# Bidirectional gated recurrence, neighborhood attention, output projection and layer norm

A Trainium2 kernel in Tile, and a series of changes to it. Each change is traced through the code, then its result is given.

The kernel normalizes and transposes the input, splits operands into a high and a low part, and projects them on the TensorEngine. Eight recurrent heads run per half of the sequence in `hgrn`: each of two 512-column groups builds state updates, a `diagonal` part in `pb` and a `level` part in `pa`, which `masked` merges into `pm`. Neighborhood attention runs in `natten_woven`: `scores` computes softmax shares into rotating `pbuf` tiles, `turned` transposes them through `pt` banks, and `sums` multiplies them by `V` into `po`. `weave` interleaves these generators with dense projection matmuls, while `tc.manual_schedule` holds the TensorEngine to code order. Outside `startup`, the other engines are ordered mainly by tile dependencies and by the slots of each tag, which go out in the order of first writes.

## The inputs

The reference program's inputs, by name, type and shape:

~~~text
x: float32 [1, 2048, 1024]
c: float32 [1, 1024]
ada_w: float32 [1, 1024, 3072]
ada_b: float32 [1, 3072]
w_in: float32 [1, 1024, 9216]
lb_logits: float32 [2, 1, 1024]
hg_norm_g: float32 [1, 128]
rpb: float32 [1, 16, 15, 31]
w_out: float32 [1, 2048, 1024]
ln_g: float32 [1, 1024]
ln_b: float32 [1, 1024]
~~~

## The kernel

This version passes the check below. Parts that the changes do not touch are left out, as marked.

~~~python
import math
from contextlib import ExitStack, contextmanager
from itertools import chain
import concourse.bass as bass
import concourse.tile as tile
from concourse import mybir
from concourse.masks import make_identity
from concourse._compat import with_exitstack
F32 = mybir.dt.float32
F32R = mybir.dt.float32r
U32 = mybir.dt.uint32
AF = mybir.ActivationFunctionType
ALU = mybir.AluOpType
PSUM = bass.MemoryType.PSUM
D = 1024
SEQ = 2048
P = 128
KT = D // P
HALF = 1024
GRP = 512
NHEAD = 8
NPAIR = 8
GW = 64
BIG = -1.0e30
ECAP = 1.0e18
ALPHA = 2.0 ** 0.25
LN_EPS = 1e-5
PRI = 1500
RMS_EPS = 1e-6
KS = (0, 8, 24, 32)
WR = 4
AHEAD = 10
@with_exitstack
def body(ctx: ExitStack, tc: tile.TileContext, t):
# ... lines 35 to 38 left out
    cp = ctx.enter_context(tc.tile_pool(name="cp", bufs=1))
    pp = ctx.enter_context(tc.tile_pool(name="pp", bufs=2, space=PSUM))
    main = ctx.enter_context(ExitStack())
    hp = main.enter_context(tc.tile_pool(name="hp", bufs=1))
    wp = main.enter_context(tc.tile_pool(name="wp", bufs=2))
    sh = main.enter_context(tc.tile_pool(name="sh", bufs=2))
    cur = {}
    @contextmanager
    def psum_phase(name, psb, pmap={}):
        with tc.tile_pool(name="p" + name, bufs=1, space=PSUM, reuse_waits="tile") as q:
            cur.update(psum=q, ps=psb, map=pmap)
            yield
    @contextmanager
    def phase(name, bufs, smap={}):
        with tc.tile_pool(name=name, bufs=1, reuse_waits="tile") as p:
            cur.update(pool=p, bufs=bufs, smap=smap)
            yield
    def dram(name, shape, dt=F32):
        if name in t:
            return t[name]
        return nc.dram_tensor(name, shape, dt, kind="Internal").ap()
# ... lines 60 to 75 left out
    def nm(s):
        cnt[0] += 1
        return f"{s}_{cnt[0]}"
    def tl(tag, dt=F32, shape=None):
        if tag in cur["smap"]:
            tag = cur["smap"][tag]
            return sh.tile([P, 512], dt, tag=tag, name=nm(tag), bufs=SH[tag])
        return cur["pool"].tile([P, 512] if shape is None else shape, dt, tag=tag, name=nm(tag), bufs=cur["bufs"].get(tag, 1))
    def short(dt=F32):
        return tl("s", dt)
    def ps(tag="mx"):
        if tag == "pj":
            return pp.tile([P, 512], F32, tag=tag, name=nm("pj"))
        tag = cur["map"].get(tag, tag)
        return cur["psum"].tile([P, 512], F32, tag=tag, name=nm("ps"), bufs=cur["ps"][tag])
    act.preload_act_table_set("natural_log_exp_and_others")
    ident = cp.tile([P, P], F32, name="ident")
    make_identity(nc, ident)
    ones = cp.tile([P, P], F32R, name="ones")
    pool.memset(ones.bitcast(F32), 1.0)
    eps_ln = cp.tile([P, 1], F32, name="eps_ln")
    pool.memset(eps_ln, LN_EPS)
    eps_rms = cp.tile([P, 1], F32, name="eps_rms")
    pool.memset(eps_rms, RMS_EPS)
    adab = cp.tile([P, 24], F32, name="adab")
    adab1 = cp.tile([P, KT], F32, name="adab1")
    shift = cp.tile([P, KT], F32, name="shift")
    scale1 = cp.tile([P, KT], F32, name="scale1")
    gatec = cp.tile([P, KT], F32, name="gatec")
    mod = {}
    def pinned(ins):
        return tc.keep_in_program_order(ins)
    def mod_silu():
        c8, r = (cp.tile([P, KT], F32, name=n) for n in ("c8", "c8r"))
# ... lines 110 to 122 left out
    def mod_load(k):
        mod["w", k] = tl("ada", shape=[P, 2 * D])
        dma(mod["w", k], t["ada_m"][k])
    def mod_sum(k):
        for s, (dst, bias) in enumerate(((shift, adab), (scale1, adab1))):
            w, c = mod["w", k][:, s * D:(s + 1) * D], slice(k, k + 1)
            dve.tensor_tensor_reduce(w, w, mod["c"], scale=1.0, scalar=bias[:, c], op0=ALU.mult, op1=ALU.add, accum_out=dst[:, c])
    gsum = cp.tile([P, KT], F32, name="gsum")
# ... lines 131 to 146 left out
    def rstd_of(dst, var):
        n = dst.shape[1]
        v = cp.tile([P, n], F32, tag=f"rs_v{n}", name=nm("v"), bufs=2)
        dve.tensor_scalar(v, var, 1.0, LN_EPS, op0=ALU.mult, op1=ALU.add)
        l = cp.tile([P, n], F32, tag=f"rs_l{n}", name=nm("l"), bufs=2)
# ... lines 152 to 166 left out
    def x_stat(mv, xs, i, pin=lambda x: x):
        st = cp.tile([P, 2, 6], F32, tag="bnst", name=nm("bnst"), bufs=4)
        for a in range(2):
            pin(dve.bn_stats(st[:, a, :], xs[i][a]))
        dve.bn_aggr(mv[:, i, :], st)
    def x_rates(mv):
        r = cp.tile([P, 4], F32, tag="xr", name=nm("xr"), bufs=2)
        rstd_of(r, mv[:, :, 1])
        b = cp.tile([P, 4], F32, tag="xb", name=nm("xb"), bufs=2)
        dve.scalar_tensor_tensor(b, mv[:, :, 0], -1.0, r, op0=ALU.mult, op1=ALU.mult)
        return mv, r, b
    def x_mv():
        return cp.tile([P, 4, 2], F32, tag="xmv", name=nm("xmv"), bufs=2)
    def x_stats(xs, pin=lambda x: x):
        mv = x_mv()
        for i in range(4):
            x_stat(mv, xs, i, pin)
        return x_rates(mv)
    def x_scale(xs, how, a, on_act=2, rows=range(4)):
        mv, r, b = how
        for i in rows:
            if i < on_act:
                act.activation(xs[i][a], xs[i][a], AF.Identity, scale=r[:, i:i + 1], bias=b[:, i:i + 1])
            else:
                dve.tensor_scalar(xs[i][a], xs[i][a], mv[:, i, 0:1], r[:, i:i + 1], op0=ALU.subtract, op1=ALU.mult)
    def h_turn(xs, k):
        pt = ps("pt")
        for i in range(4):
            pe.transpose(pt[:, i * P:(i + 1) * P], xs[i][k // 4][:, (k % 4) * P:(k % 4 + 1) * P], ident)
        return pt
    def h_high(pt, k, hi, early=False):
        tmp = short()
        act.activation(tmp, pt, AF.Identity, scale=scale1[:, k:k + 1], bias=shift[:, k:k + 1])
# ... lines 200 to 204 left out
    def h_piece(xs, k, hi, lo):
        tmp = h_high(h_turn(xs, k), k, hi)
        dve.tensor_tensor(lo, tmp, hi, op=ALU.subtract)
    hts = {}
    def h_alloc():
        for g in range(2):
            for k in range(KT):
                for s in range(2):
                    hts[g, k, s] = hp.tile([P, GRP], F32R, tag=f"h{g}_{k}_{s}", name=nm("h"))
    def load_split(src, nb, alloc=None, pri=PRI, raws=None):
        his, los = [], []
        with tc.high_priority(offset=pri):
            for i in range(nb):
                raw = raws() if raws else wp.tile([P, 512], F32, tag="wraw", name=nm("wr"), bufs=WR)
# ... lines 219 to 221 left out
                else:
                    hi = wp.tile([P, 512], F32R, tag="whi", name=nm("wh"), bufs=4)
                    lo = wp.tile([P, 512], F32R, tag="wlo", name=nm("wl"), bufs=4)
# ... lines 225 to 229 left out
    def proj_mm(pz, his, los, g, k):
        wh = his[k // 4][:, (k % 4) * P:(k % 4 + 1) * P]
        wl = los[k // 4][:, (k % 4) * P:(k % 4 + 1) * P]
        for n, (a, b) in enumerate(((wh, hts[g, k, 0]), (wh, hts[g, k, 1]), (wl, hts[g, k, 0]))):
            pe.matmul(pz, a, b, start=(k == 0 and n == 0), stop=(k == KT - 1 and n == 2))
    def vproj(src, dst, half, feed=None, fine=False):
        his, los = feed.take(4) if feed else load_split(lambda i: src[:, i * 512:(i + 1) * 512], 4)
        for t2 in range(2):
# ... lines 238 to 258 left out
    lbt = cp.tile([P, 16], F32, name="lbt")
    l1m = cp.tile([P, 16], F32, name="l1m")
    lg = cp.tile([P, 16], F32, name="lbl")
# ... lines 262 to 269 left out
    normg = cp.tile([P, 1], F32, name="normg")
    sfb, pdb, pd_i, msk = [], [], [0], {}
    def hgrn_init():
        p = cur["pool"]
        msk["mskd"] = p.tile([P, 3, 32], F32, tag="mskd", name="mskd")
        dma(msk["mskd"], t["mskd"])
        for i in range(2):
            b = p.tile([P, 2 * P], F32, tag=f"pdb{i}", name=f"pdb{i}")
            pool.memset(b, 0.0)
            pdb.append(b)
        for u in range(NHEAD):
            sfb.append(p.tile([P, P], F32, tag=f"sfb{u}", name=f"sfb{u}"))
    def sigmoid(e):
        dve.tensor_scalar_min(e, e, ECAP)
        act.activation(e, e, AF.Ln, bias=1.0)
        act.activation(e, e, AF.Exp, scale=-1.0)
    def rms_out(u, g, o_sb, sg, tok):
        sq = tl("t")
        act.activation(sq, o_sb, AF.Square)
        sh_ = tl("rh", F32R)
        dve.tensor_copy(sh_, sq)
        sl_ = tl("rl", F32R)
        dve.tensor_tensor(sl_, sq, sh_, op=ALU.subtract)
        yield
        pss = ps("ss")
        pe.matmul(pss, ones, sh_, start=True, stop=False)
        pe.matmul(pss, ones, sl_, start=False, stop=True)
        r = tl("t")
        act.activation(r, pss, AF.Ln, scale=1.0 / 128.0, bias=eps_rms)
        act.activation(r, r, AF.Exp, scale=-0.5)
        dve.tensor_mul(r, r, o_sb)
        yv = tl("t")
        dve.tensor_tensor(yv, r, sg, op=ALU.mult)
        dma(yT[u][:, tok:tok + 512], yv)
    def v4(tl, b):
        return tl.rearrange("p (n c) -> p n c", c=b)
    HCOL = (("f", 2048), ("b", 3072), ("q", 0), ("i", 1024), ("g", 4096))
    KUS = 0.68
    def hgrn_dense(u, half, bygroup=False, reload=None, feed=None):
        st = {"e": {}, "q": {}, "v": {}, "sg": {}}
        def out(n, g, pz):
# ... lines 311 to 353 left out
    HTOT = 2 * len(HCOL) * KT * KUS
    def hgrn(u, half, st, tail):
        zs, qs, sgs, vts = st["e"], st["q"], st["sg"], st["v"]
        S = {}
# ... lines 358 to 361 left out
        def rates(d, g):
# ... lines 363 to 365 left out
            L = tl("g")
# ... lines 367 to 380 left out
        def ends(d, g, c, k):
# ... lines 382 to 397 left out
            return de
        def turned(src, tag):
            pk = ps("tr")
            for b in range(4):
                pe.transpose(pk[:, b * P:(b + 1) * P], src[:, b * P:(b + 1) * P], ident)
            ke = tl(tag)
            act.activation(ke, pk, AF.Copy)
            return ke
        def updates(ke, v):
            pu = ps("pu")
            for b in range(4):
                pe.matmul(pu[:, b * P:(b + 1) * P], ke[:, b * P:(b + 1) * P], v[:, b * P:(b + 1) * P], start=True, stop=True)
            return pu
# ... lines 411 to 422 left out
        def diagonal_factors(g, cs, ks):
# ... lines 424 to 436 left out
            return kx, qx
        def diagonal(kx, qx):
            pb = ps("pb")
            for b in range(4):
                for k0, n, dst in ((0, 64, b * 64), (32, 32, 256 + b * 32)):
                    for j in range(4):
                        o = (b * 4 + j) * 64
                        pe.matmul(pb[j * 32:(j + 1) * 32, dst:dst + n], kx[:, o + k0:o + k0 + 32], qx[:, o:o + n],
                                  start=True, stop=True, skip_group_check=True, tile_position=(0, j * 32))
            return pb
        def level_factors(w, g, cs, ks):
            n2 = 512 // (2 * w)
            xq, xk = tl("x"), tl("x")
            cv = {d: cs[d].rearrange("p (n s c) -> p n s c", s=2, c=w) for d in range(2)}
            kv = {d: ks[d].rearrange("p (n s c) -> p n s c", s=2, c=w) for d in range(2)}
            xqv = xq.rearrange("p (n s c) -> p n s c", s=2, c=w)
            xkv = xk.rearrange("p (n s c) -> p n s c", s=2, c=w)
            rf = cv[0][:, :, 0, w - 1:w].to_broadcast([P, n2, w])
            rb = cv[1][:, :, 1, 0:1].to_broadcast([P, n2, w])
            dve.tensor_tensor(xkv[:, :, 0, :], rf, cv[0][:, :, 0, :], op=ALU.subtract)
            dve.tensor_tensor(xqv[:, :, 1, :], cv[0][:, :, 1, :], rf, op=ALU.subtract)
            dve.tensor_tensor(xkv[:, :, 1, :], rb, cv[1][:, :, 1, :], op=ALU.subtract)
            dve.tensor_tensor(xqv[:, :, 0, :], cv[1][:, :, 0, :], rb, op=ALU.subtract)
            act.activation(xk, xk, AF.Exp)
            act.activation(xq, xq, AF.Exp)
            dve.tensor_mul(xkv[:, :, 0, :], xkv[:, :, 0, :], kv[0][:, :, 0, :])
            dve.tensor_mul(xkv[:, :, 1, :], xkv[:, :, 1, :], kv[1][:, :, 1, :])
            dve.tensor_mul(xq, xq, qs[g])
            return xk, xq
        def level(w, pa, xk, xq):
            for b in range(4):
                for s0 in range(0, P, 32):
                    t0 = b * P + (s0 // 64 if w == 32 else 1 - s0 // 64) * 64
                    pe.matmul(pa[s0:s0 + 32, t0:t0 + 64], xk[:, b * P + s0:b * P + s0 + 32], xq[:, t0:t0 + 64],
                              start=True, stop=True, skip_group_check=True, tile_position=(0, s0))
        def masked(pa, pb):
            pm = tl("pm")
            act.activation(pm, pa, AF.Copy)
            pd = pdb[pd_i[0] % 2]
            pd_i[0] += 1
            for m, (o, src) in enumerate(((0, v4(pb[:, 0:256], 64)[:, :, 0:32]), (0, v4(pb[:, 256:384], 32)), (P, v4(pb[:, 0:256], 64)[:, :, 32:64]))):
                dve.copy_predicated(v4(pd[:, o:o + P], 32), msk["mskd"][:, m:m + 1, :].to_broadcast([P, 4, 32]).bitcast(U32), src)
            for j in range(4):
                sl = slice(j * 32, (j + 1) * 32)
                dve.tensor_tensor(v4(pm, P)[sl, :, sl], v4(pd[sl, 0:P], 32), v4(pd[sl, P:2 * P], 32), op=ALU.add)
            return pm
        def outputs(g, v, pm):
            po = ps("po")
            for b in range(4):
                sl = slice(b * P, (b + 1) * P)
# ... lines 487 to 493 left out
        for g in range(2):
# ... lines 495 to 506 left out
            kx, qx = diagonal_factors(g, cs, ks)
            yield 3
            next(tail, None)
            forward_states(g, updates(ke0, v))
            ke1 = turned(de1, "ke")
            yield 3
            next(tail, None)
            pu = updates(ke1, v)
            if g == 0:
                ub = tl("ub")
                act.activation(ub, pu, AF.Copy)
                ubs[g] = ub
            else:
                ubs[g] = pu
            lf = [(w, *level_factors(w, g, cs, ks)) for w in (32, 64)]
            yield 6
            next(tail, None)
            pb = diagonal(kx, qx)
            pa = ps("pa")
            for w, xk, xq in lf:
                level(w, pa, xk, xq)
            pm = masked(pa, pb)
            yield 5
            outputs(g, v, pm)
        for _ in tail:
            pass
        return hgrn_tail(u, half, sgs, ubs, decs, qibs, os_, decb_all)
    HSUM = 54
    def hgrn_tail(u, half, sgs, ubs, decs, qibs, os_, decb_all):
        R = None
        if half == 0:
            ds_ = tl("dsuf", shape=[P, 8])
            pool.memset(ds_[:, 7:8], 1.0)
# ... lines 540 to 542 left out
        for g in (1, 0):
            po = os_[g]
            pend = []
            for b in range(3, -1, -1):
# ... lines 547 to 556 left out
                R = rn
# ... lines 558 to 585 left out
    def bias_fill():
        bigt = tl("big", shape=[P, 448])
        pool.memset(bigt, BIG)
        rows = tint.rearrange("a j q r h k -> (a j q) (r h k)").rearrange("(x y) m -> y x m", y=P)
        src = bigt.rearrange("p (o m) -> p o m", o=1).to_broadcast([P, 3, 448])
        pinned(dma(rows[:, :, 0:448], src))
        pinned(dma(rows[:, :, 960:1408], src))
    def bias_rows():
        rp = cp.tile([120, 62], F32, name="rp")
        for hh in range(2):
            src = t["rpb"][0, hh * 15, 0:1]
            pinned(dma(rp[:, hh * 31:hh * 31 + 31], bass.AP(src.tensor, src.offset, [[930, 8], [31, 15], [1, 31]])))
        return rp
    def bias_tables(rp):
        nbt = tl("nb", shape=[P, 3072])
        pool.memset(nbt, BIG)
        def put(j, i0, i1, kc0, dk, s0, ds):
            n = i1 - i0
            o = j * 1024 + i0 * 64 + kc0
            dst = bass.AP(nbt.tensor, nbt[:, o:o + 1].offset, [[nbt.ap[0][0], 120], [64 + dk, n], [32, 2], [1, 16]])
            src = bass.AP(rp.tensor, rp[:, s0:s0 + 1].offset, [list(rp.ap[0]), [ds, n], [31, 2], [1, 16]])
            pinned(dve.tensor_scalar(dst, src, 8.0, None, op0=ALU.mult))
# ... lines 608 to 613 left out
    def bias_pair(p):
        src = nb_d[p * 15:(p + 1) * 15].rearrange("r (q m) -> r q m", m=64)
        pinned(dma(tint[p].rearrange("j q r h k -> r (j q) (h k)")[7:15], src[3:11]))
        pinned(dma(tedge[p].rearrange("j q r h k -> r (j q) (h k)"), src))
    JT = (0, 1, 1, 2)
    def table_ap(tab, nrow, jt, nq, row0, n):
        base = tab[jt, 0, row0, 0, 0:1]
        return bass.AP(tab.tensor, base.offset, [[64, nq], [nrow * 64, 16], [1, n * 64]])
    def load_bias(p, j, kind):
# ... lines 623 to 627 left out
        elif kind == "top":
            dma(bf[0:64, 0:11 * 64], table_ap(tint[p], 22, jt, 4, 4, 11))
            dma(bf[64:128, 0:8 * 64], table_ap(tedge[p], 15, jt, 4, 4, 8))
            pool.memset(bf[64:128, 8 * 64:11 * 64], BIG)
        else:
            pool.memset(bf[0:64, 0:4 * 64], BIG)
            dma(bf[0:64, 4 * 64:12 * 64], table_ap(tedge[p], 15, jt, 4, 0, 8))
            dma(bf[64:128, 0:12 * 64], table_ap(tint[p], 22, jt, 4, 4, 12))
        return bt
    pbuf, pb_i = [], [0]
    def natten_init(n, half):
        pbuf.clear()
        cur["bias"] = (11, 15)[half]
        for i in range(n):
            b = tl("pbuf")
            pool.memset(b[:, 352:512], 0.0)
            pbuf.append(b)
        keysets.clear()
        for i in range(2 - half):
            keysets.append({z: tl(f"{z}{i}", F32R, [P, (12, 28)[half] * GW]) for z in ("KA", "KB", "KL")})
    NCOL = (("q", 5120), ("k", 6144), ("g", 8192))
    NCOL0 = (("k", 6144), ("q", 5120), ("g", 8192))
    def evac(pt):
        raw = tl("raw")
        with tc.high_priority(offset=PRI):
            act.activation(raw, pt, AF.Copy)
        return raw
    class Feed:
        def __init__(self, cts):
            self.cts, self.raws, self.tiles = cts, [], []
        def load(self, n):
            while len(self.raws) < min(n, len(self.cts)):
                wv = t["w_in"][self.cts[len(self.raws)]]
                with tc.high_priority(offset=PRI):
                    self.raws.append([])
                    for i in range(2):
                        raw = wp.tile([P, 512], F32, tag="wraw", name=nm("wr"), bufs=WR)
                        dma(raw, wv[:, i * 512:(i + 1) * 512])
                        self.raws[-1].append(raw)
        def split(self, n):
            self.load(n)
            while len(self.tiles) < min(n, len(self.cts)):
                self.tiles.append(([], []))
                for raw in self.raws[len(self.tiles) - 1]:
                    hi = wp.tile([P, 512], F32R, tag="whi", name=nm("wh"), bufs=4)
                    lo = wp.tile([P, 512], F32R, tag="wlo", name=nm("wl"), bufs=4)
# ... lines 674 to 677 left out
    class Chunks:
        def __init__(self, srcs):
            self.srcs, self.raws, self.tiles, self.taken, self.due = srcs, [], [], 0, []
        def load(self, n):
            while len(self.raws) < min(n, len(self.srcs)):
                with tc.high_priority(offset=PRI):
                    raw = wp.tile([P, 512], F32, tag="wraw", name=nm("wr"), bufs=WR)
                    dma(raw, self.srcs[len(self.raws)])
                    self.raws.append(raw)
        def split(self, ahead=WR):
# ... lines 688 to 691 left out
            hi = wp.tile([P, 512], F32R, tag="whi", name=nm("wh"), bufs=4)
            lo = wp.tile([P, 512], F32R, tag="wlo", name=nm("wl"), bufs=4)
# ... lines 694 to 697 left out
        def free(self, lag=2):
            self.due.append(lag)
        def tick(self):
            self.due = [n - 1 for n in self.due]
            while self.due and self.due[0] <= 0:
                self.due.pop(0)
                self.split()
        def take(self, n):
            self.taken += n
            return Part(self, self.taken - n, 0), Part(self, self.taken - n, 1)
    class Part:
        def __init__(self, feed, at, s):
            self.feed, self.at, self.s = feed, at, s
        def __getitem__(self, i):
            return self.feed.tiles[self.at + i][self.s]
    def first_srcs():
        r = [t["w_v"][0][:, i * 512:(i + 1) * 512] for i in range(4)]
        for u in range(1, 8):
            if u % 2 == 0:
                r += [t["w_v"][u // 2][:, i * 512:(i + 1) * 512] for i in range(4)]
            r += [t["w_in"][c // P + u][:, i * 512:(i + 1) * 512] for _, c in NCOL0 for i in range(2)]
        return r + [t["w_in"][c // P][:, i * 512:(i + 1) * 512] for _, c in HCOL for i in range(2)]
    def first_stream(st, feed):
# ... lines 721 to 740 left out
        st.piece(*todo.pop())
    def natten_stream(p, half, feed=None, bygroup=False):
        raws = {n: [None, None] for n, _ in NCOL}
        def gen():
            for gs in ((0,), (1,)) if bygroup else ((0, 1),):
                for n, c in NCOL:
# ... lines 747 to 755 left out
                    for g in gs:
                        pz = ps("pj")
                        for k in range(KT):
# ... lines 759 to 761 left out
                            if feed and g == gs[-1] and k == 2:
                                feed.split(i + 2)
                            yield KUS
        return raws, gen()
    NLEN = 2 * len(NCOL) * KT * KUS
    VLEN = 8 * 2.9
    def vstream(*pairs):
        for p2 in pairs:
            for _ in vproj(t["w_v"][p2], nv_d[p2], 1):
                yield 2.9
    TILE = ((0, 11), (4, 15), (12, 15), (20, 12))
    KIND = ("top", "mid", "mid", "bot")
    KBASE = (0, 4)
    KPIECE = (((0, 8, 0, 0), (8, 12, 1, 0)), ((0, 8, "k0", 0), (8, 12, "k1", 0), (12, 16, 0, 0), (16, 20, 0, 256), (20, 28, 1, 0)))
    keysets = []
    class Prep:
        def __init__(self, p, half, raws):
            self.p, self.half, self.raws = p, half, raws
            self.Q, self.V, self.sg, self.bias, self.bk = {}, {}, {}, {}, {}
        def fetch(self, name):
            store, n0, n1 = {"q": (nq_d, 0, 512), "g": (ng_d, 0, 512), "k0": (nk_d, 0, 512), "k1": (nk_d, 512, 768)}[name]
            raw = tl("bk")
            dma(raw[:, 0:n1 - n0], store[self.p][:, n0:n1])
            self.bk[name] = raw
        def src(self, n, R):
            if self.half == 0:
                return self.raws[n][0]
            return self.bk[n] if R == 1 else self.raws[n][R - 2]
# ... lines 790 to 800 left out
        def k(self, i):
            a, b, src, off = KPIECE[self.half][i]
            n = (b - a) * GW
            raw = (self.bk[src] if src in self.bk else self.raws["k"][src])[:, off:off + n]
            o = slice(a * GW, b * GW)
            top, bot = slice(0, 64), slice(64, 128)
            keys = keysets[self.p % len(keysets)]
            keep = pinned if src in self.bk else lambda x: x
            for z, x, y in (("KA", top, bot), ("KB", bot, top)):
                z = keys[z]
                keep(act.activation(z[x, o], raw[x], AF.Copy))
                dma(z[y, o].bitcast(F32), z[x, o].bitcast(F32))
                dve.tensor_tensor(keys["KL"][x, o], raw[x], z[x, o], op=ALU.subtract)
        def v(self, c, tag=None):
            vt = tl(tag or ("V2" if c > 4 else "V"))
            tok = (KBASE[self.half] + c * 4) * GW
            for j in range(4):
                src = nv_d[self.p // 2][tok + KS[j], self.p % 2 * P:self.p % 2 * P + 1]
                dma(vt[:, j * P:(j + 1) * P], bass.AP(src.tensor, src.offset, [[GW * 256, 4], [256, 32], [1, P]]))
            self.V[c] = vt
        def gate(self, R):
            raw = self.src("g", R)
            sg = tl("sg")
            keep = pinned if raw is self.bk.get("g") else lambda x: x
            keep(act.activation(sg, raw, AF.Exp, scale=-1.0))
            sigmoid(sg)
            dve.tensor_tensor(sg, raw, sg, op=ALU.mult)
            self.sg[R] = sg
        def piece(self, n, g):
            if n == "k":
# ... lines 831 to 836 left out
            else:
                self.gate(0)
        def table(self, kind, j):
            key = kind, JT[j]
            if key not in self.bias:
                self.bias[key] = load_bias(self.p, j, kind)
            return self.bias[key]
    class Natten:
        def __init__(self, st):
            self.st, self.p, self.half = st, st.p, st.half
            self.r_base = KBASE[self.half]
            self.po, self.left = {}, {}
            self.order = [(R, j) for R in ((1, 2, 3) if self.half else (0,)) for j in range(4)]
        def scores(self, R, j):
            k0, nr = TILE[R]
            bt = self.st.table(KIND[R], j)
            nk = nr * 32
            scs = [ps("sc"), ps("sc")]
            qs = [z[:, j * P:(j + 1) * P] for z in self.st.Q[R]]
            keys = keysets[self.p % len(keysets)]
            def kv(z):
                return keys[z].rearrange("p (r c) -> p r c", c=GW)[:, k0 - self.r_base:k0 - self.r_base + nr, KS[j]:KS[j] + 32]
            for hh in range(2):
                pe.matmul(scs[hh][:, 0:nk], qs[hh], kv(("KA", "KB")[hh]), start=True, stop=False, skip_group_check=True)
            for hh in range(2):
                hs_ = slice(hh * 64, hh * 64 + 64)
                pe.matmul(scs[hh][:, 0:nk], qs[hh][hs_], kv("KL")[hs_], start=False, stop=True, skip_group_check=True)
            out, mxs = [], []
            def shifted(hh):
                s, sc = pbuf[pb_i[0] % len(pbuf)], scs[hh]
                pb_i[0] += 1
                mx = cp.tile([P, 3], F32, tag="mx", name=nm("mx"), bufs=6)
                out.append(s)
                mxs.append(mx)
                return dve.tensor_tensor_reduce(s[:, 0:nk].rearrange("p (r c) -> p r c", c=32), sc[:, 0:nk].rearrange("p (r c) -> p r c", c=32),
                                                bt[:, 0:nr, hh, :], scale=-0.125, scalar=3.0e38, op0=ALU.add, op1=ALU.min, accum_out=mx[:, 0:1])
            def powers(hh):
                s, mx = out[hh], mxs[hh]
                act.activation(s[:, 0:nk], s[:, 0:nk], AF.Exp, scale=-1.0, bias=mx[:, 0:1], accum_out=mx[:, 1:2])
            def shares(hh):
                s, mx = out[hh], mxs[hh]
                dve.reciprocal(mx[:, 2:3], mx[:, 1:2])
                dve.tensor_scalar(s[:, 0:nk], s[:, 0:nk], mx[:, 2:3], 1.0, op0=ALU.mult, op1=ALU.mult)
            with tc.high_priority(offset=PRI):
                if self.half:
                    for hh in range(2):
                        shifted(hh)
                        powers(hh)
                        shares(hh)
                else:
                    for hh in range(2):
                        pinned(shifted(hh))
                    for f in (powers, shares):
                        for hh in range(2):
                            f(hh)
            return out
        def turned(self, R, ss):
            nch = (TILE[R][1] * 32 + P - 1) // P
            pts = []
            for hh, s in enumerate(ss):
                ptp = ps("pt")
                for c in range(nch):
                    pe.transpose(ptp[:, c * P:(c + 1) * P], s[:, c * P:(c + 1) * P], ident)
                pt = tl("pt")
                with tc.high_priority(offset=PRI):
                    if hh == 0:
                        dve.tensor_copy(pt[:, 0:nch * P], ptp[:, 0:nch * P])
                    else:
                        act.activation(pt[:, 0:nch * P], ptp[:, 0:nch * P], AF.Copy)
                pts.append(pt)
            return pts
        def sums(self, R, j, pts):
            if R not in self.po:
                self.po[R] = ps("po")
                self.left[R] = 4
            c0 = (TILE[R][0] - self.r_base) // 4
            nch = (TILE[R][1] * 32 + P - 1) // P
            for c in range(nch):
                for hh in range(2):
                    hs_ = slice(hh * 64, hh * 64 + 64)
                    pe.matmul(self.po[R][hs_, j * P:(j + 1) * P], self.st.V[c0 + c][:, j * P + hh * 64:j * P + hh * 64 + 64], pts[hh][:, c * P:(c + 1) * P],
                              start=(c == 0), stop=(c == nch - 1), skip_group_check=True, tile_position=(0, hh * 64))
            self.left[R] -= 1
            if self.left[R] == 0:
                yv = tl("yv")
                y4 = yv.rearrange("p (r j c) -> p j r c", j=4, c=16)
                o4 = self.po[R].rearrange("p (j r c) -> p j r c", j=4, c=16)[:, :, ::-1, :]
                s4 = self.st.sg[R].rearrange("p (r j c) -> p j r c", j=4, c=16)
                with tc.high_priority(offset=PRI):
                    for j in range(4):
                        dve.tensor_tensor(y4[:, j], o4[:, j], s4[:, j], op=ALU.mult)
                dma(yT[8 + self.p][:, R * 512:(R + 1) * 512], yv)
    def prep_now(st):
        return {0: [(st.k, 3), (st.k, 4)], 1: [(st.q, 3), (st.gate, 2)], 2: [(st.v, 5), (st.v, 6)], 4: [(st.gate, 3), (st.table, "bot", 0)],
                6: [(st.table, "bot", 1)], 7: [(st.table, "bot", 3)]}
    def prep_next(st):
        return {0: [(st.fetch, "q")], 1: [(st.fetch, "k0")], 2: [(st.fetch, "k1")], 3: [(st.fetch, "g")], 4: [(st.q, 1)], 5: [(st.k, 0)],
                6: [(st.v, 0), (st.v, 1), (st.v, 2)], 7: [(st.q, 2)], 8: [(st.k, 1), (st.k, 2), (st.table, "mid", 0)],
                10: [(st.v, 3), (st.v, 4), (st.table, "mid", 1)], 11: [(st.table, "mid", 3), (st.gate, 1)]}
    def first_next(st):
        return {0: [(st.v, 0)], 1: [(st.table, "top", 0), (st.v, 1)], 2: [(st.v, 2)], 3: [(st.table, "top", 1)]}
    def natten_woven(st, nxt, pipe, extra=None, finish=False):
        n = Natten(st)
        if st.half:
            now, later = prep_now(st), prep_next(nxt) if nxt else {}
        else:
            now, later = {0: [(st.table, "top", 3)]}, first_next(nxt) if nxt else {}
        extra = extra or {}
        for i, (R, j) in enumerate(n.order):
            pipe.append([n, R, j, n.scores(R, j)])
            if i % 2 and len(pipe) > 2:
                for _ in range(2):
                    m, r, c, pts = pipe.pop(0)
                    m.sums(r, c, pts)
            yield 1
            turn(pipe, 2)
            yield 1
            for f, *a in now.get(i, []) + later.get(i, []) + extra.get(i, []):
                f(*a)
        if finish:
            m, r, c, pts = pipe.pop(0)
            m.sums(r, c, pts)
            yield 1
            turn(pipe, 1)
            yield 1
            m, r, c, pts = pipe.pop(0)
            m.sums(r, c, pts)
    def turn(pipe, n):
        if len(pipe) >= n:
            m, r, c, ss = pipe[-n]
            pipe[-n][3] = m.turned(r, ss)
    SH = {"e": 8, "q": 4, "vt": 4, "gt": 2, "sg": 4, "bk": 4}
    HPS = ({"tr": 1, "pu": 1, "pa": 1, "pb": 1, "po": 2}, {"ss": "po", "pc": "po"})
    NPS = {"sc": 2, "pt": 2, "po": 2}
    HB = {"c": 3, "qi0": 1, "qi1": 2, "v": 2, "pm": 1, "ub": 1, "Sf": 5, "Sb": 5, "pd": 1, "dec": 4, "decb": 1, "dsuf": 1, "g": 3, "ei": 1, "de": 2, "ke": 1, "kx": 1, "qx": 1, "x": 4, "t": 2, "cl": 3, "rh": 1, "rl": 1}
    SB_ = {"ada": 4, "x": 16, "nb": 1}
    NB0 = {"V": 6, "pbuf": 4, "pt": 4, "yv": 1, "bias": 3, "x": 8, "s": 3}
    NB1 = {"V": 6, "pbuf": 5, "pt": 4, "yv": 1, "bias": 3, "Q": 6}
    SMS = {"raw": "e", "s": "sg", "w0": "bk", "w1": "q", "w2": "vt", "w2l": "gt", "vo": "vt"}
    SM0 = {"raw": "e", "Q": "q", "sg": "sg", "e": "e", "q": "q", "vo": "vt", "gt": "gt"}
    SMH = {"V0": "gt", "e": "e", "q": "q", "vo": "vt", "gt": "gt", "sg": "sg", "raw": "e", "bk": "bk"}
    SM1 = {"raw": "e", "sg": "sg", "vo": "vt", "bk": "bk", "V2": "q", "wr": "vt", "wr2": "gt"}
    def startup():
        dma(adab, t["ada_b"])
        ws = [([], []) for _ in NCOL0]
        wraw = [[tl("raw"), tl("raw")] for _ in NCOL0]
        feed = Chunks(first_srcs())
        def w_load(a):
            for i in range(3):
                dma(wraw[i][a], t["w_in"][NCOL0[i][1] // P][:, a * 512:(a + 1) * 512])
        def w_split(i, a):
            hi, lo = tl(f"w{i}", F32R), tl("w2l" if i == 2 else f"w{i}", F32R)
            act.activation(hi, wraw[i][a], AF.Copy)
            dve.tensor_tensor(lo, wraw[i][a], hi, op=ALU.subtract)
            ws[i][0].append(hi)
            ws[i][1].append(lo)
# ... lines 993 to 1003 left out
        def turn_(g, k):
            pts[g, k] = h_turn(xs[g], k)
        def high(g, k):
            tmps[g, k] = h_high(pts[g, k], k, hts[g, k, 0], True)
        def low(g, k):
            dve.tensor_tensor(hts[g, k, 1], tmps[g, k], hts[g, k, 0], op=ALU.subtract)
        def stat(g, i):
            x_stat(mvs[g], xs[g], i)
        def rates(g):
            how[g] = x_rates(mvs[g])
        def scale(g, a, n, rows=range(4)):
            x_scale(xs[g], how[g], a, n, rows)
        for i in range(4):
# ... lines 1017 to 1075 left out
    def first_half(raws, feed):
# ... lines 1077 to 1084 left out
        def rows(g):
            xs[g] = x_load(2 + g)
        how = {}
        def stats(g):
            how[g] = x_stats(xs[g], pinned)
        def scale(g, a):
            x_scale(xs[g], how[g], a)
        def piece(g, k):
            a, b = short(F32R), short(F32R)
            h_piece(xs[g], k, a, b)
            dma(hs[k][:, 0, g * GRP:(g + 1) * GRP], a.bitcast(F32))
            dma(hs[k][:, 1, g * GRP:(g + 1) * GRP], b.bitcast(F32))
# ... lines 1097 to 1120 left out
        return r
    def border_dense(dense):
        yield from vstream(0)
        yield from dense
        yield from vstream(1)
    BTOT = NLEN + 2 * VLEN
    def drain(gen):
        while True:
            try:
                next(gen)
            except StopIteration as e:
                return e.value
    def weave(mix, dense, total, steps, last=0, ahead=0.0):
        got, done, cum = [], [0.0], 0.0
        def upto(x):
            while done[0] < x and not got:
                try:
                    done[0] += next(dense)
                except StopIteration as e:
                    got.append(e.value)
        share = HTOT / total if last else 1.0
        upto(ahead)
        while True:
            try:
                cum += next(mix)
            except StopIteration as e:
                tail = e.value
                break
            upto(ahead + (total * share - ahead) * cum / steps)
        if last:
            for i, _ in enumerate(tail):
                upto(total * (share + (1 - share) * (i + 1) / last))
        upto(1e9)
        return tail, got[0]
# ... lines 1155 to 1161 left out
    def reload(g):
        for k in range(KT):
            for s in range(2):
                hts[g, k, s] = hp.tile([P, GRP], F32R, tag=f"h{g}_{k}_{s}", name=nm("h"))
                dma(hts[g, k, s].bitcast(F32), hs[k][:, s, g * GRP:(g + 1) * GRP])
    with psum_phase("h", *HPS), phase("h", HB, SMH), tc.manual_schedule(engines={mybir.EngineType.PE}):
        hgrn_init()
        tail = iter(())
        for i in range(16):
            half, u = divmod(i, 8)
            if i < 15:
                nxt = hgrn_dense((i + 1) % 8, (i + 1) // 8, i in (6, 7), reload if i == 6 else None)
                tail, st = weave(hgrn(u, half, st, tail), nxt, HTOT, HSUM)
            else:
                raws, dense = natten_stream(0, 1)
                st0 = Prep(0, 1, raws)
                for n in ("q", "k0", "k1", "g"):
                    st0.fetch(n)
                for c in (0, 1):
                    st0.v(c, "V0")
                weave(hgrn(u, half, st, tail), border_dense(dense), BTOT, HSUM, 9)
    wo, parts = {}, {}
    def load_wo(k, n, hi, lo, eng):
        raw = tl("wr")
        dma(raw, t["w_out"][k * P:(k + 1) * P, n * 512:(n + 1) * 512])
        act.activation(hi, raw, AF.Copy)
        eng.tensor_tensor(lo, raw, hi, op=ALU.subtract)
        wo[k, n] = (hi, lo)
    wraws = {}
    def wo_load(n, *ks):
        for k in ks:
            wraws[k, n] = tl("wr2" if k in (4, 5) else "wr")
            dma(wraws[k, n], t["w_out"][k * P:(k + 1) * P, n * 512:(n + 1) * 512])
    def wo_split(n, *ks):
        for k in ks:
            hi, lo = (hp.tile([P, GRP], F32R, tag=f"h{n}_{k}_{s}", name=nm("wo")) for s in range(2))
            tc.keep_in_program_order(act.activation(hi, wraws[k, n], AF.Copy))
            dve.tensor_tensor(lo, wraws[k, n], hi, op=ALU.subtract)
            wo[k, n] = (hi, lo)
    def y_raw(tt, q):
        raw = wp.tile([P, 512], F32, tag="wraw", name=nm("yr"), bufs=WR)
        dma(raw.rearrange("p (a b) -> p a b", b=P), yq[q][:, :, tt * P:(tt + 1) * P])
        return raw
    def y_load(tt, q, alloc=None):
# ... lines 1206 to 1208 left out
        else:
            hi = wp.tile([P, 512], F32R, tag="whi", name=nm("yh"), bufs=4)
            lo = wp.tile([P, 512], F32R, tag="wlo", name=nm("yl"), bufs=4)
# ... lines 1212 to 1215 left out
    def y_early(*tts):
        for tt in tts:
            for q in range(2):
                yraws[tt, q] = y_raw(tt, q)
    def y_split(*tts):
        for tt in tts:
            for q in range(2):
                hi = wp.tile([P, 512], F32R, tag="whi", name=nm("yh"), bufs=4)
                lo = wp.tile([P, 512], F32R, tag="wlo", name=nm("yl"), bufs=4)
# ... lines 1225 to 1227 left out
    def y_mm(pz, n, q, yhl, i, first, last):
# ... lines 1229 to 1233 left out
        pe.matmul(pz, yl[:, kk], wh, start=False, stop=last)
    def out_part(tt, pz, q0, q1, s0, s1):
        for q in range(q0, q1):
            yhl = y_load(tt, q)
            for i in range(4):
                for n in range(2):
                    y_mm(pz[n], n, q, yhl, i, q == s0 and i == 0, q == s1 - 1 and i == 3)
# ... lines 1241 to 1257 left out
    def out_last(tt, pz):
        yhl = [y_load(tt, q, lambda: tl("yl", F32R)) for q in range(4)]
        for n in range(2):
            for q in range(4):
                for i in range(4):
                    y_mm(pz[n], n, q, yhl[q], i, q == 0 and i == 0, q == 3 and i == 3)
    def out_fin(tt, pz, lng, lnb, gt):
        tk = slice(tt * P, (tt + 1) * P)
        xt = [tl("xt"), tl("xt")]
        st = cp.tile([P, 2, 6], F32, tag="bnst", name=nm("bnst"), bufs=4)
# ... lines 1268 to 1278 left out
        mv = cp.tile([P, 2], F32, tag="bnmv", name=nm("bnmv"), bufs=4)
        dve.bn_aggr(mv, st)
        r = cp.tile([P, 1], F32, tag="bnr", name=nm("bnr"), bufs=4)
# ... lines 1282 to 1284 left out
        for n in range(2):
            dve.scalar_tensor_tensor(xt[n], xt[n], r, lnb[n], op0=ALU.mult, op1=ALU.add)
            dma(out[tk, n * 512:(n + 1) * 512], xt[n])
    NE = 4
    LU = 6
    LP = 0
    with psum_phase("n1", NPS), phase("n1", NB1, SM1), tc.manual_schedule(engines={mybir.EngineType.PE}):
        natten_init(5, 1)
        st = st0
        for f, *a in ((st.k, 0), (st.k, 1), (st.k, 2), (st.q, 1), (st.table, "mid", 0), (st.table, "mid", 1), (st.v, 2), (st.v, 3), (st.table, "mid", 3), (st.q, 2), (st.v, 4), (st.gate, 1)):
            f(*a)
        vs = vstream(2, 3)
        for _ in range(5):
            next(vs)
        pipe = []
        cts = [(c + u * P) // P for u in range(1, 8) for _ in range(2 if u == 7 else 1) for n, c in NCOL]
        feed = Feed(cts)
        feed.at = 0
        for u in range(8):
            nxt, extra = None, None
            if u < 7:
                raws, dense = natten_stream(u + 1, 1, feed, u + 1 == 7)
                total = NLEN
                if u == 0:
# ... lines 1309 to 1324 left out
    OB = {"xt": 6}
    SMO = {"raw": "e", "yl": "e", "lnc": "sg", "lnd": "gt", "tmp": "vt", "wr": "q"}
# ... lines 1327 to 1377 left out
def kernel(**inputs):
# ... lines 1379 to 1382 left out
    for name, a in _arrays(inputs).items():
        arrays[f"in_{name}"] = a
        t[name] = nc.dram_tensor(f"in_{name}", a.shape, mybir.dt.from_np(a.dtype), kind="ExternalInput").ap()
    t["out"] = nc.dram_tensor("out_0", (SEQ, D), F32, kind="ExternalOutput").ap()
# ... lines 1387 to 1391 left out
~~~

## The check

Each version is built for the chip and then run in the instruction-level simulator with its race detector on. The run must end, and the outputs must be finite and agree with the reference within bounds. A version can fail by a data race (a PSUM bank conflict among them), a semaphore race, a deadlock, NaN or inf, wrong values, a read of memory that it has not written, or a refusal by the build. The simulator fills memory that was never written with NaN and refuses most reads of bytes that still belong to an earlier tile. Tile gives a tile its slot at its first write; tiles of one tag take their slots in the order in which the code first writes them, while other ready work may be reordered; a deadlock over slots is found when the kernel is built.

## Change 1, to the kernel above

This one passes the check and is taken as given; a later change starts from it.

~~~diff
--- before.py
+++ after.py
@@ -465,10 +465,10 @@
             return xk, xq
         def level(w, pa, xk, xq):
             for b in range(4):
-                for s0 in range(0, P, 32):
-                    t0 = b * P + (s0 // 64 if w == 32 else 1 - s0 // 64) * 64
-                    pe.matmul(pa[s0:s0 + 32, t0:t0 + 64], xk[:, b * P + s0:b * P + s0 + 32], xq[:, t0:t0 + 64],
-                              start=True, stop=True, skip_group_check=True, tile_position=(0, s0))
+                for s0 in (0, 64):
+                    t0 = s0 if w == 32 else s0 ^ 64
+                    pe.matmul(pa[s0:s0 + 64, b * P + t0:b * P + t0 + 64], xk[:, b * P + s0:b * P + s0 + 64],
+                              xq[:, b * P + t0:b * P + t0 + 64], start=True, stop=True, skip_group_check=True, tile_position=(0, s0))
         def masked(pa, pb):
             pm = tl("pm")
             act.activation(pm, pa, AF.Copy)
@@ -518,10 +518,10 @@
                 ubs[g] = ub
             else:
                 ubs[g] = pu
+            pb = diagonal(kx, qx)
             lf = [(w, *level_factors(w, g, cs, ks)) for w in (32, 64)]
             yield 6
             next(tail, None)
-            pb = diagonal(kx, qx)
             pa = ps("pa")
             for w, xk, xq in lf:
                 level(w, pa, xk, xq)
@@ -645,6 +645,16 @@
         keysets.clear()
         for i in range(2 - half):
             keysets.append({z: tl(f"{z}{i}", F32R, [P, (12, 28)[half] * GW]) for z in ("KA", "KB", "KL")})
+        if half:
+            keysets[0]["Z"] = tl("Z", F32R, [P, 2 * 512])
+            pool.memset(keysets[0]["Z"][64:128, 0:512].bitcast(F32), 0.0)
+            pool.memset(keysets[0]["Z"][0:64, 512:1024].bitcast(F32), 0.0)
+    def alone(st, R):
+        z = keysets[0]["Z"]
+        with tc.high_priority(offset=PRI):
+            for hh in range(2):
+                hs_ = slice(hh * 64, hh * 64 + 64)
+                act.activation(z[hs_, hh * 512:(hh + 1) * 512], st.Q[R][hh][hs_], AF.Copy)
     NCOL = (("q", 5120), ("k", 6144), ("g", 8192))
     NCOL0 = (("k", 6144), ("q", 5120), ("g", 8192))
     def evac(pt):
@@ -944,6 +954,8 @@
         extra = extra or {}
         for i, (R, j) in enumerate(n.order):
             pipe.append([n, R, j, n.scores(R, j)])
+            if st.half and j == 2 and (R < 3 or nxt):
+                alone(*((st, R + 1) if R < 3 else (nxt, 1)))
             if i % 2 and len(pipe) > 2:
                 for _ in range(2):
                     m, r, c, pts = pipe.pop(0)
@@ -975,7 +987,7 @@
     SMS = {"raw": "e", "s": "sg", "w0": "bk", "w1": "q", "w2": "vt", "w2l": "gt", "vo": "vt"}
     SM0 = {"raw": "e", "Q": "q", "sg": "sg", "e": "e", "q": "q", "vo": "vt", "gt": "gt"}
     SMH = {"V0": "gt", "e": "e", "q": "q", "vo": "vt", "gt": "gt", "sg": "sg", "raw": "e", "bk": "bk"}
-    SM1 = {"raw": "e", "sg": "sg", "vo": "vt", "bk": "bk", "V2": "q", "wr": "vt", "wr2": "gt"}
+    SM1 = {"raw": "e", "sg": "sg", "vo": "vt", "yv": "vt", "bk": "bk", "V2": "q", "wr": "vt", "wr2": "gt"}
     def startup():
         dma(adab, t["ada_b"])
         ws = [([], []) for _ in NCOL0]
@@ -1289,9 +1301,9 @@
     LU = 6
     LP = 0
     with psum_phase("n1", NPS), phase("n1", NB1, SM1), tc.manual_schedule(engines={mybir.EngineType.PE}):
-        natten_init(5, 1)
+        natten_init(4, 1)
         st = st0
-        for f, *a in ((st.k, 0), (st.k, 1), (st.k, 2), (st.q, 1), (st.table, "mid", 0), (st.table, "mid", 1), (st.v, 2), (st.v, 3), (st.table, "mid", 3), (st.q, 2), (st.v, 4), (st.gate, 1)):
+        for f, *a in ((st.k, 0), (st.k, 1), (st.k, 2), (st.q, 1), (alone, st, 1), (st.table, "mid", 0), (st.table, "mid", 1), (st.v, 2), (st.v, 3), (st.table, "mid", 3), (st.q, 2), (st.v, 4), (st.gate, 1)):
             f(*a)
         vs = vstream(2, 3)
         for _ in range(5):
~~~

## Change 2, to the kernel above

~~~diff
--- before.py
+++ after.py
@@ -465,10 +465,10 @@
             return xk, xq
         def level(w, pa, xk, xq):
             for b in range(4):
-                for s0 in range(0, P, 32):
-                    t0 = b * P + (s0 // 64 if w == 32 else 1 - s0 // 64) * 64
-                    pe.matmul(pa[s0:s0 + 32, t0:t0 + 64], xk[:, b * P + s0:b * P + s0 + 32], xq[:, t0:t0 + 64],
-                              start=True, stop=True, skip_group_check=True, tile_position=(0, s0))
+                for s0 in (0, 64):
+                    t0 = s0 if w == 32 else s0 ^ 64
+                    pe.matmul(pa[s0:s0 + 64, b * P + t0:b * P + t0 + 64], xk[:, b * P + s0:b * P + s0 + 64],
+                              xq[:, b * P + t0:b * P + t0 + 64], start=True, stop=True, skip_group_check=True, tile_position=(0, s0))
         def masked(pa, pb):
             pm = tl("pm")
             act.activation(pm, pa, AF.Copy)
@@ -518,10 +518,10 @@
                 ubs[g] = ub
             else:
                 ubs[g] = pu
+            pb = diagonal(kx, qx)
             lf = [(w, *level_factors(w, g, cs, ks)) for w in (32, 64)]
             yield 6
             next(tail, None)
-            pb = diagonal(kx, qx)
             pa = ps("pa")
             for w, xk, xq in lf:
                 level(w, pa, xk, xq)
@@ -773,6 +773,13 @@
     KIND = ("top", "mid", "mid", "bot")
     KBASE = (0, 4)
     KPIECE = (((0, 8, 0, 0), (8, 12, 1, 0)), ((0, 8, "k0", 0), (8, 12, "k1", 0), (12, 16, 0, 0), (16, 20, 0, 256), (20, 28, 1, 0)))
+    KC, KW = (0, 8, 24, 40), (24, 32, 32, 24)
+    def crows(R, j):
+        return 5 if j in (0, 3) and TILE[R][1] == 15 else 4
+    VROWS = ([[(j, 0, c) for j in range(4)] for c in range(3)],
+             [[(1, 1, 0), (2, 1, 0), (0, 1, 0), (3, 1, 0)], [(1, 1, 1), (2, 1, 1), (0, 1, 1), (3, 1, 1)], [(1, 1, 2), (2, 1, 2), (0, 1, 2), (3, 1, 2)],
+              [(1, 1, 3), (2, 1, 3), (0, 2, 0), (3, 2, 0)], [(1, 3, 0), (2, 3, 0), (0, 3, 0), (3, 3, 0)], [(1, 3, 1), (2, 3, 1), (0, 3, 1), (3, 3, 1)],
+              [(1, 3, 2), (2, 3, 2), (0, 3, 2), (3, 3, 2)], [(0, 2, 1), (3, 2, 1), (0, 2, 2), (3, 2, 2)]])
     keysets = []
     class Prep:
         def __init__(self, p, half, raws):
~~~

The change turns `level` into 64-row matmuls, issues `diagonal` before `level_factors`, and adds the tables `KC`, `KW` and `VROWS` and the function `crows`, which nothing calls yet. Two things are to be checked: whether the 64-row matmuls write the same blocks of `pa` with the same products, and whether the single `pb` slot is free where the PE order now has `diagonal` write it.

At `w == 32`, `s0` is 0 or 64 and `t0 = s0`, so each `b` gets its two diagonal 64 by 64 blocks. At `w == 64`, `t0 = s0 ^ 64` gives the other two. Before, rows 0 and 32 shared one 64-column block and rows 64 and 96 another, at the same places, and each element is still one `xk` column times one `xq` column over 128 partitions. Every matmul has `start=True, stop=True`; the Trainium skill's page "PSUM — Partial Sum Buffer" says this clears written-bits, not data, so finished blocks of the bank survive.

Tag `pb` has one slot, and the printed code requests it only in `diagonal`. The last readers of a `pb` tile are the three `copy_predicated` calls of `masked`, which stand in the code before the next group's `diagonal`. `kx` and `qx` are written by `diagonal_factors`, two `yield 3` steps earlier. The moved call overtakes `level_factors`, `yield 6` and one `tail` step, and `rms_out` takes its `ss` bank from `po`. Code order therefore stays feasible. The new tables have no caller.

Verdict: it passes the check.

Result: the version passed the check.

## Change 3, on top of change 1

~~~diff
--- before.py
+++ after.py
@@ -870,7 +870,11 @@
                 pe.matmul(scs[hh][:, 0:nk], qs[hh], kv(("KA", "KB")[hh]), start=True, stop=False, skip_group_check=True)
             for hh in range(2):
                 hs_ = slice(hh * 64, hh * 64 + 64)
-                pe.matmul(scs[hh][:, 0:nk], qs[hh][hs_], kv("KL")[hs_], start=False, stop=True, skip_group_check=True)
+                if self.half and j % 2 == 0:
+                    o = hh * 512 + j * P
+                    pe.matmul(scs[hh][:, 0:nk], keys["Z"][:, o:o + P], kv("KL"), start=False, stop=True, skip_group_check=True)
+                else:
+                    pe.matmul(scs[hh][:, 0:nk], qs[hh][hs_], kv("KL")[hs_], start=False, stop=True, skip_group_check=True)
             out, mxs = [], []
             def shifted(hh):
                 s, sc = pbuf[pb_i[0] % len(pbuf)], scs[hh]
@@ -983,7 +987,7 @@
     HB = {"c": 3, "qi0": 1, "qi1": 2, "v": 2, "pm": 1, "ub": 1, "Sf": 5, "Sb": 5, "pd": 1, "dec": 4, "decb": 1, "dsuf": 1, "g": 3, "ei": 1, "de": 2, "ke": 1, "kx": 1, "qx": 1, "x": 4, "t": 2, "cl": 3, "rh": 1, "rl": 1}
     SB_ = {"ada": 4, "x": 16, "nb": 1}
     NB0 = {"V": 6, "pbuf": 4, "pt": 4, "yv": 1, "bias": 3, "x": 8, "s": 3}
-    NB1 = {"V": 6, "pbuf": 5, "pt": 4, "yv": 1, "bias": 3, "Q": 6}
+    NB1 = {"V": 6, "pbuf": 4, "pt": 4, "bias": 3, "Q": 6}
     SMS = {"raw": "e", "s": "sg", "w0": "bk", "w1": "q", "w2": "vt", "w2l": "gt", "vo": "vt"}
     SM0 = {"raw": "e", "Q": "q", "sg": "sg", "e": "e", "q": "q", "vo": "vt", "gt": "gt"}
     SMH = {"V0": "gt", "e": "e", "q": "q", "vo": "vt", "gt": "gt", "sg": "sg", "raw": "e", "bk": "bk"}
~~~

For even `j` in the second half, the `KL` matmul now takes its queries from `Z` and contracts over all 128 partitions; `NB1` drops to four `pbuf` and loses `yv`. Two things are to be checked: whether `Z` holds the queries of the current `R` at both even `j`, and whether all 128 partitions of the `KL` window and of `Z` are written and the unwanted half contributes zero.

In the second half `n.order` runs `R` 1, 2, 3 with `j` 0 to 3. `(alone, st, 1)` fills `Z` before the loop, and `natten_woven` calls `alone` after the scores of `j == 2`, with `R + 1` or `(nxt, 1)`. Only `j` 0 and 2 read `Z`, so both reads fall between one fill and the next. The sources are ready: `(st.q, 2)` comes before the pair starts, `(st.q, 3)` at step 1, and `nxt` gets `(st.q, 1)` at step 4, ahead of step 10.

`natten_init` zeroes rows 64–127 of columns 0–511 and rows 0–63 of columns 512–1023, and `alone` writes the other two quarters. `Prep.k` writes `KL` for both `top` and `bot`. Pieces 0 to 2 cover rows 0–15 for `R` 1, and pieces 3 and 4, called at step 0, reach row 27. The other head's finite `KL` rows meet zeros, so the 64-row product is unchanged.

`natten_init(4, 1)` fits four `pbuf` slots, and `SM1` sends `yv` to `vt` before `NB1` is consulted.

Verdict: it passes the check.

Result: the version passed the check.

## Change 4, on top of change 2

~~~diff
--- before.py
+++ after.py
@@ -640,7 +640,7 @@
         cur["bias"] = (11, 15)[half]
         for i in range(n):
             b = tl("pbuf")
-            pool.memset(b[:, 352:512], 0.0)
+            pool.memset(b[:, 264:512], 0.0)
             pbuf.append(b)
         keysets.clear()
         for i in range(2 - half):
@@ -820,11 +820,12 @@
                 dve.tensor_tensor(keys["KL"][x, o], raw[x], z[x, o], op=ALU.subtract)
         def v(self, c, tag=None):
             vt = tl(tag or ("V2" if c > 4 else "V"))
-            tok = (KBASE[self.half] + c * 4) * GW
-            for j in range(4):
-                src = nv_d[self.p // 2][tok + KS[j], self.p % 2 * P:self.p % 2 * P + 1]
-                dma(vt[:, j * P:(j + 1) * P], bass.AP(src.tensor, src.offset, [[GW * 256, 4], [256, 32], [1, P]]))
-            self.V[c] = vt
+            for i, (j, R, e) in enumerate(VROWS[self.half][c]):
+                row, n = (TILE[R][0] + e * crows(R, j), crows(R, j))
+                n = min(n, TILE[R][0] + TILE[R][1] - row) if j in (0, 3) else n
+                src = nv_d[self.p // 2][row * GW + KC[j], self.p % 2 * P:self.p % 2 * P + 1]
+                dma(vt[0:n * KW[j], i * P:(i + 1) * P], bass.AP(src.tensor, src.offset, [[GW * 256, n], [256, KW[j]], [1, P]]))
+                self.V[row, j, n] = vt[0:n * KW[j], i * P:(i + 1) * P]
         def gate(self, R):
             raw = self.src("g", R)
             sg = tl("sg")
@@ -857,12 +858,13 @@
         def scores(self, R, j):
             k0, nr = TILE[R]
             bt = self.st.table(KIND[R], j)
-            nk = nr * 32
+            kw = KW[j]
+            nk, b0 = nr * kw, KC[j] - KS[j]
             scs = [ps("sc"), ps("sc")]
             qs = [z[:, j * P:(j + 1) * P] for z in self.st.Q[R]]
             keys = keysets[self.p % len(keysets)]
             def kv(z):
-                return keys[z].rearrange("p (r c) -> p r c", c=GW)[:, k0 - self.r_base:k0 - self.r_base + nr, KS[j]:KS[j] + 32]
+                return keys[z].rearrange("p (r c) -> p r c", c=GW)[:, k0 - self.r_base:k0 - self.r_base + nr, KC[j]:KC[j] + kw]
             for hh in range(2):
                 pe.matmul(scs[hh][:, 0:nk], qs[hh], kv(("KA", "KB")[hh]), start=True, stop=False, skip_group_check=True)
             for hh in range(2):
@@ -875,8 +877,8 @@
                 mx = cp.tile([P, 3], F32, tag="mx", name=nm("mx"), bufs=6)
                 out.append(s)
                 mxs.append(mx)
-                return dve.tensor_tensor_reduce(s[:, 0:nk].rearrange("p (r c) -> p r c", c=32), sc[:, 0:nk].rearrange("p (r c) -> p r c", c=32),
-                                                bt[:, 0:nr, hh, :], scale=-0.125, scalar=3.0e38, op0=ALU.add, op1=ALU.min, accum_out=mx[:, 0:1])
+                return dve.tensor_tensor_reduce(s[:, 0:nk].rearrange("p (r c) -> p r c", c=kw), sc[:, 0:nk].rearrange("p (r c) -> p r c", c=kw),
+                                                bt[:, 0:nr, hh, b0:b0 + kw], scale=-0.125, scalar=3.0e38, op0=ALU.add, op1=ALU.min, accum_out=mx[:, 0:1])
             def powers(hh):
                 s, mx = out[hh], mxs[hh]
                 act.activation(s[:, 0:nk], s[:, 0:nk], AF.Exp, scale=-1.0, bias=mx[:, 0:1], accum_out=mx[:, 1:2])
@@ -897,31 +899,35 @@
                         for hh in range(2):
                             f(hh)
             return out
-        def turned(self, R, ss):
-            nch = (TILE[R][1] * 32 + P - 1) // P
+        def turned(self, R, j, ss):
+            cw = crows(R, j) * KW[j]
+            nch = -(-TILE[R][1] // crows(R, j))
             pts = []
             for hh, s in enumerate(ss):
                 ptp = ps("pt")
                 for c in range(nch):
-                    pe.transpose(ptp[:, c * P:(c + 1) * P], s[:, c * P:(c + 1) * P], ident)
+                    pe.transpose(ptp[0:cw, c * P:(c + 1) * P], s[:, c * cw:(c + 1) * cw], ident)
                 pt = tl("pt")
                 with tc.high_priority(offset=PRI):
                     if hh == 0:
-                        dve.tensor_copy(pt[:, 0:nch * P], ptp[:, 0:nch * P])
+                        dve.tensor_copy(pt[0:cw, 0:nch * P], ptp[0:cw, 0:nch * P])
                     else:
-                        act.activation(pt[:, 0:nch * P], ptp[:, 0:nch * P], AF.Copy)
+                        act.activation(pt[0:cw, 0:nch * P], ptp[0:cw, 0:nch * P], AF.Copy)
                 pts.append(pt)
             return pts
         def sums(self, R, j, pts):
             if R not in self.po:
                 self.po[R] = ps("po")
                 self.left[R] = 4
-            c0 = (TILE[R][0] - self.r_base) // 4
-            nch = (TILE[R][1] * 32 + P - 1) // P
+            k0, nr = TILE[R]
+            cr = crows(R, j)
+            nch = -(-nr // cr)
             for c in range(nch):
+                n = min(cr, nr - c * cr) if j in (0, 3) else cr
+                v = self.st.V[k0 + c * cr, j, n]
                 for hh in range(2):
                     hs_ = slice(hh * 64, hh * 64 + 64)
-                    pe.matmul(self.po[R][hs_, j * P:(j + 1) * P], self.st.V[c0 + c][:, j * P + hh * 64:j * P + hh * 64 + 64], pts[hh][:, c * P:(c + 1) * P],
+                    pe.matmul(self.po[R][hs_, j * P:(j + 1) * P], v[:, hh * 64:hh * 64 + 64], pts[hh][0:n * KW[j], c * P:(c + 1) * P],
                               start=(c == 0), stop=(c == nch - 1), skip_group_check=True, tile_position=(0, hh * 64))
             self.left[R] -= 1
             if self.left[R] == 0:
@@ -934,7 +940,7 @@
                         dve.tensor_tensor(y4[:, j], o4[:, j], s4[:, j], op=ALU.mult)
                 dma(yT[8 + self.p][:, R * 512:(R + 1) * 512], yv)
     def prep_now(st):
-        return {0: [(st.k, 3), (st.k, 4)], 1: [(st.q, 3), (st.gate, 2)], 2: [(st.v, 5), (st.v, 6)], 4: [(st.gate, 3), (st.table, "bot", 0)],
+        return {0: [(st.k, 3), (st.k, 4)], 1: [(st.q, 3), (st.gate, 2)], 2: [(st.v, 7), (st.v, 5), (st.v, 6)], 4: [(st.gate, 3), (st.table, "bot", 0)],
                 6: [(st.table, "bot", 1)], 7: [(st.table, "bot", 3)]}
     def prep_next(st):
         return {0: [(st.fetch, "q")], 1: [(st.fetch, "k0")], 2: [(st.fetch, "k1")], 3: [(st.fetch, "g")], 4: [(st.q, 1)], 5: [(st.k, 0)],
@@ -970,8 +976,8 @@
             m.sums(r, c, pts)
     def turn(pipe, n):
         if len(pipe) >= n:
-            m, r, c, ss = pipe[-n]
-            pipe[-n][3] = m.turned(r, ss)
+            m, r, j, ss = pipe[-n]
+            pipe[-n][3] = m.turned(r, j, ss)
     SH = {"e": 8, "q": 4, "vt": 4, "gt": 2, "sg": 4, "bk": 4}
     HPS = ({"tr": 1, "pu": 1, "pa": 1, "pb": 1, "po": 2}, {"ss": "po", "pc": "po"})
     NPS = {"sc": 2, "pt": 2, "po": 2}
~~~

The change narrows the key windows of `j` 0 and 3 to 24 columns, packs `V` by `VROWS`, and sizes the transposes and sums by `crows`. Two things are to be checked: whether every `(row, j, n)` key that `sums` looks up was stored by an earlier `v` call, and whether every column of `s` that `turned` transposes past `nk` holds finite data that cannot alter the sums.

In the first half `v` and `sums` both step rows 0, 4, 8 with `n` 4, or 3 at row 8 for `j` 0 and 3. In the second half `R` 1 reads rows 4, 8, 12, 16 (`j` 1, 2) and 4, 9, 14 (`j` 0, 3), stored by `v(0)` to `v(3)`. `R` 2 reads 12, 16, 20, 24 from `v(2)` to `v(5)`, and for `j` 0, 3 row 12 from `v(3)` and 17, 22 from `v(7)`. `R` 3 reads 20, 24, 28 from `v(4)` to `v(6)`. Calls 7, 5 and 6 come at step 2, while `R` 2 is first summed at step 7. Their three `V2` tiles fit four `q` slots, because the previous pair's last sums come at step 1.

`turned` passes `nk` in three cases: 288 against 264, 384 against 352, 512 against 480. The memset from 264 makes these columns finite. Columns 264–287 may later hold older shares, but `n` = 3 makes `sums` read only 72 rows. Columns 352–383 in the first half and 480–511 in the second are never written by `scores`, so they stay zero. The narrower windows lose no neighbor: `put` lays 16 columns per query, and clamped at the edges these stay in columns 0–23 for `j` 0 and 40–63 for `j` 3; `b0` is 8 for `j` 3, so the bias slice follows the keys.

Verdict: it passes the check.

Result: the version passed the check.

## Change 5, on top of change 4

~~~diff
--- before.py
+++ after.py
@@ -910,9 +910,9 @@
                 pt = tl("pt")
                 with tc.high_priority(offset=PRI):
                     if hh == 0:
-                        dve.tensor_copy(pt[0:cw, 0:nch * P], ptp[0:cw, 0:nch * P])
+                        dve.tensor_copy(pt[:, 0:nch * P], ptp[:, 0:nch * P])
                     else:
-                        act.activation(pt[0:cw, 0:nch * P], ptp[0:cw, 0:nch * P], AF.Copy)
+                        act.activation(pt[:, 0:nch * P], ptp[:, 0:nch * P], AF.Copy)
                 pts.append(pt)
             return pts
         def sums(self, R, j, pts):
~~~

The change makes both copies in `turned` move all 128 partitions of `ptp` into `pt` instead of only the first `cw`. Two things are to be checked: whether every partition of `ptp` that the copies read was written in the current tile, and whether the `sums` matmuls read only those partitions of `pt` that hold transposed shares.

In the first half `crows(0, j)` is 4 and `KW` is 24 for `j` 0 and 3, so `cw` is 96. The transposes write `ptp[0:cw, c * P:(c + 1) * P]` for three chunks, which is partitions 0–95 of columns 0–383. The copies now read `ptp[:, 0:nch * P]`, all 128 partitions of the same columns. Nothing writes partitions 96–127 of this tile: `ps("pt")` only hands out the bank. Those 32 partitions still hold bytes of the tile that had the bank earlier, and the simulator refuses the read. `j` 1 and 2 have `cw` 128 and are fully written; `R` 1 and 2 of the second half would repeat the fault with `cw` 120.

`sums` reads `pts[hh][0:n * KW[j], c * P:(c + 1) * P]`. With `n` at most `crows(R, j)`, that is at most `cw` rows, and every one of them was transposed in this call. The extra rows of `pt` therefore reach no matmul, and a chip would give the same sums. Only the simulator's rule is broken, at the copy out of `ptp`.

Verdict: it reads memory that it has not written, or goes out of bounds.

Result: the version read memory that it had not written, or went out of bounds.

~~~text
RuntimeError: Attempt to read data for psum tensor ps_220_1141 (id: 37) accessed memory that's potentially conflicting with
  - ps_164_812 (line 90, id: 27)
~~~

## Change 6, to the kernel above

~~~diff
--- before.py
+++ after.py
@@ -466,8 +466,8 @@
         def level(w, pa, xk, xq):
             for b in range(4):
                 for s0 in range(0, P, 32):
-                    t0 = b * P + (s0 // 64 if w == 32 else 1 - s0 // 64) * 64
-                    pe.matmul(pa[s0:s0 + 32, t0:t0 + 64], xk[:, b * P + s0:b * P + s0 + 32], xq[:, t0:t0 + 64],
+                    t0 = b * P + (s0 ^ w) // w * w
+                    pe.matmul(pa[s0:s0 + 32, t0:t0 + w], xk[:, b * P + s0:b * P + s0 + 32], xq[:, t0:t0 + w],
                               start=True, stop=True, skip_group_check=True, tile_position=(0, s0))
         def masked(pa, pb):
             pm = tl("pm")
@@ -518,10 +518,10 @@
                 ubs[g] = ub
             else:
                 ubs[g] = pu
+            pb = diagonal(kx, qx)
             lf = [(w, *level_factors(w, g, cs, ks)) for w in (32, 64)]
             yield 6
             next(tail, None)
-            pb = diagonal(kx, qx)
             pa = ps("pa")
             for w, xk, xq in lf:
                 level(w, pa, xk, xq)
~~~

The change gives each `level` matmul a column block of width `w` at `(s0 ^ w) // w * w` instead of a fixed 64 columns, and issues `diagonal` before `level_factors`. Two things are to be checked: whether the single `pb` slot is free where `diagonal` now writes it, and whether the two `level` passes write every element of `pa` that `masked` copies into `pm`.

Tag `pb` has one slot, requested in the printed code only by `diagonal`. Its last readers are the three `copy_predicated` calls in `masked`, which the code places before the next group's `diagonal`; `kx` and `qx` come from `diagonal_factors`, earlier still. The earlier call finds its slot free.

At `w` = 32, `(s0 ^ w) // w * w` is 32, 0, 96, 64 for `s0` = 0, 32, 64, 96, and each matmul writes 32 columns. At `w` = 64 it is 64, 64, 0, 0, with 64 columns. Rows 0–31 thus get columns 32–63 and 64–127 of each 128-column block, never 0–31. Each 32-row group misses its own diagonal block, which over four `b` is 128 of 512 columns in every partition.

`masked` begins with `act.activation(pm, pa, AF.Copy)`, which reads the whole tile. The missing blocks still belong to tiles that held that bank before, so the simulator refuses the read. A chip would not be harmed: the four `tensor_tensor` adds into `v4(pm, P)[sl, :, sl]` overwrite exactly these blocks.

Verdict: it reads memory that it has not written, or goes out of bounds.

Result: the version read memory that it had not written, or went out of bounds.

~~~text
RuntimeError: Attempt to read data for psum tensor ps_1019_5630 (id: 256) accessed memory that's potentially conflicting with
  - ps_146_641 (line 90, id: 20)
  - ps_929_5101 (line 90, id: 235)
~~~
